# A change to a kernel

A Trainium2 kernel in raw Bass. Each change is traced through the code before it is run; then its result is given, and at the end why.

## The inputs

From the reference program:

~~~python
D_MODEL = 1024
BATCH = 1
SEQ = 512
DEPTH = 2
DEC_BATCH = 1
DEC_SEQ = 32
PAST_LEN = 256
CHUNK = 64
Q_BLOCK = 128
H_A = 4
D_A = D_MODEL // 16
DV_A = 2 * D_A
ATT_WIDTH = H_A * DV_A
H_M = 4
D_M = D_MODEL // 16
ML_WIDTH = H_M * D_M
CONV_CH = D_MODEL // 4
CONV_K = 3
MIX_WIDTH = ATT_WIDTH + ML_WIDTH + CONV_CH
H_X = 4
D_X = D_MODEL // H_X
N_MEM = 256
D_FF = -(-8 * D_MODEL // (3 * 256)) * 256
NUM_BUCKETS = 32
MAX_DISTANCE = 128
EPS = 1e-6
IN_WIDTHS = (H_A * 2 * D_A, H_A * 2 * D_A, H_A * DV_A, ML_WIDTH, ML_WIDTH, ML_WIDTH, ML_WIDTH, H_M, H_M, CONV_CH, CONV_CH, CONV_CH)
IN_COLS = sum(IN_WIDTHS)
kernel_name = 'hybrid_streaming_encoder_step'
~~~

## The kernel

This version passes the check below. Parts that the changes do not touch are left out, as marked.

~~~python
import math
from contextlib import ExitStack
import concourse.bass as bass
import numpy as np
from concourse import mybir
F32 = mybir.dt.float32
F32R = mybir.dt.float32r
I32 = mybir.dt.int32
ALU = mybir.AluOpType
ACT = mybir.ActivationFunctionType
AX = mybir.AxisListType
P = 128
D = 1024
KT = D // P
SEQ, DEC, PAST, N_MEM = 512, 32, 256, 256
DEPTH = 2
T = SEQ + DEC
HALF = T // 2
HALVES = ((0, HALF), (HALF, T))
H_A, D_A, DV_A = 4, 64, 128
H_M, D_M, L_M = 4, 64, 64
NC_M = SEQ // L_M + 1
TM = NC_M * L_M
HC = H_M * NC_M
H_X, D_X = 4, 256
D_FF = 2816
FT = D_FF // P
FFH = FT // 2
EPS = 1e-6
MASKED = -1e30
BIAS_SCALE = 8.0
NQ = SEQ // P
OFF = {}
# ... lines 34 to 38 left out
ML_FILL = [("qa", 1), ("ka", 1)]
ATT_FILL = [("va", 1), ("ck", 0), ("qa", 2), ("ka", 2), ("va", 2), ("qa", 3), ("ka", 3), ("va", 3),
            ("ck", 1), ("cv", 0), ("ck", 2), ("ck", 3), ("cv", 1)]
TAIL_FILL = [("ck", 4), ("ck", 5)]
CROSS_FILL = [[("cq", 2), ("cq", 3), ("cv", 2)], [("cq", 4), ("cq", 5), ("ck", 6), ("ck", 7)],
              [("cq", 6), ("cq", 7), ("cv", 3)]]
FINISHED = (4, 5, 0, 1, 2, 3)
KORD = (0, 1, 4, 5, 6, 7, 2, 3)
C_ID, C_ANTI, C_BLK, C_MASK, C_SEL, C_CHUNK, C_HOT = 0, 128, 256, 384, 448, 704, 713
C_ALL = C_HOT + 640
RAW, LA = 3, 1
NHL = LA + 1
# ... lines 51 to 72 left out
    units, tiles, steps = [], [], []
# ... lines 74 to 85 left out
        for n, (w, r0, nk, c0, k0) in enumerate(parts):
# ... lines 87 to 104 left out
        for n, (before, behind) in enumerate(phases):
# ... lines 106 to 170 left out
    def residual(kind, m0=0):
        for m in range(m0, KT):
            steps.extend(tile(kind, m))
            if m and kind != "down0":
                steps.append(("stat", (kind, m - 1)))
        if kind != "down0":
            steps.append(("stat", (kind, KT - 1)))
# ... lines 178 to 216 left out
def banks_of(kind, j):
    banks = {"params": (0,), "norm_sum": (2,), "norm": (2, 3), "rows_last": (1,), "rows_carry": (2,), "rows_turn": (0,),
             "ml_score": (0, 1, 2, 3), "ml_turn": (0, 1, 2, 3), "ml_state": (0, 2), "ml_out": (1, 3), "a_turn": (0, 1, 2, 3), "a_score": (0, 1), "a_prob": (2,), "a_mix": (3,),
             "mk_turn": (3,), "f_sum": (2,), "f_scale": (2, 3), "x_keys": (3,), "x_prob": (2,), "x_mix": (2, 3)}
    if kind == "x_score":
        return (job(j) % 2,)
    return banks.get(kind, ())
def job(j):
    return (NQ + 1) * j[0] + j[1]
class Plan:
    def __init__(self):
        self.units, self.tiles, self.steps, self.early = build_units()
# ... lines 229 to 240 left out
PLAN = Plan()
SUMS = [step for step in PLAN.steps if step[0] in ("norm_sum", "f_sum")]
INS = ["x_prompt", "x_sample", "mem_prompt", "cache_att_k", "cache_att_v", "cache_mem_k", "cache_mem_v",
# ... lines 244 to 246 left out
OUTS = [("y_prompt", (1, SEQ, D)), ("y_sample", (1, DEC, D)),
# ... lines 248 to 254 left out
EVEN_ODD = ((0, D_M), (D_M, P))
def ml_blocks(b):
    return [(b, c) for c in range(NC_M - 1)] if b < 2 else [(0, NC_M - 1), (1, NC_M - 1)]
def att_shape(i):
    return (P, P * i, P * (i + 1)) if i < NQ else (DEC, SEQ, PAST + DEC)
def hybrid_streaming_encoder_step(nc, dram, out):
    ctx = ExitStack()
    with ctx:
        ctx.enter_context(nc.allow_non_contiguous_dma(reason="a few short rows of parameters and states"))
        def sb(name, shape, dt=F32):
            return ctx.enter_context(nc.sbuf_tensor(name, shape, dt))
        def sem(name):
            return ctx.enter_context(nc.semaphore(name))
# ... lines 268 to 270 left out
        raw = sb("raw", [P, RAW, KT, P])
# ... lines 272 to 275 left out
        bias8 = sb("bias8", [P, H_A, SEQ])
        const = sb("const", [P, C_HOT])
# ... lines 278 to 312 left out
        def region(name, shape, dt=F32, at=None):
            words = int(np.prod(shape[1:]))
            if at is None:
                at = top[0]
                top[0] += (words + 7) // 8 * 8
            assert at + words <= size, (name, at + words, size)
            return nc.alloc_sbuf_tensor_at(name, shape, dt, offset=base + 4 * at)
        FW = FFH * T
# ... lines 321 to 384 left out
        hot = region("hot", [32, 640])
        rb = region("rb", [32, H_A])
        trow = region("trow", [H_A, 640])
        y_st = region("y_st", [P, NQ + 1, D], at=0)
        y_tmp = region("y_tmp", [P, 2, T], at=(NQ + 1) * D)
        g_next, g_cross, g_ffn = par[:, 0:8], par[:, 8:16], par[:, 16:24]
        g_att, g_ml, w_conv = par[:, 24:28], par[:, 28:30], par[:, 30:36]
        def bank(name):
            return ctx.enter_context(nc.psum_tensor(name, [P, 512], F32))
        proj = [[bank(f"proj{s}{h}") for h in range(2)] for s in range(2)]
        wk = [bank(f"work{b}") for b in range(4)]
        raw_in = [sem(f"raw_in{r}") for r in range(RAW)]
        split_hi, split_lo = sem("split_hi"), sem("split_lo")
        unit_done = sem("unit_done")
        slot_free = [sem(f"slot_free{s}") for s in range(2)]
        full = [sem(f"full{b}") for b in range(4)]
        free = [sem(f"free{b}") for b in range(4)]
        params_in, bias_in, rows_spread = sem("params_in"), sem("bias_in"), sem("rows_spread")
        root_ready = sem("root_ready")
# ... lines 404 to 423 left out
        sems = [*raw_in, split_hi, split_lo, unit_done, *slot_free, *full, *free, params_in, bias_in, rows_spread, root_ready, xn_hi_s, xn_lo_s, xg_hi_s, xg_lo_s, sq_ready, sq_added, head_sq, pads_set,
                o_sig, biased, ls_in, ls_out, scan_done, carry_done, gate_in, gate_exp, diag_done, conv_done, lam_sums,
                lam_exp, lam_done, ml_exp, ml_dec, ml_h, *past_in, a_neg, a_exp, a_ready, *xmem_in, x_negd, x_exp, x_ready,
                xo_hi_s, hid_in, g_act_s, hid_hi_s, hid_lo_s, k_stored, mk_stored, mv_stored, *v_stored, stored, own_dve,
                own_act]
        units, tiles, steps = PLAN.units, PLAN.tiles, PLAN.steps
        def mixers_stored(e):
            e.wait_ge(stored, 16 * 10)
            e.wait_ge(k_stored, 32 * H_A)
            for r in range(2):
                e.wait_ge(v_stored[r], 32 * (H_A // 2))
        def head_tile(k):
            return att_o[:, k, :] if k < H_A else mq[:, k - H_A, 0:T] if k < 6 else oc[:, k - 6, :]
        def next_operand(name):
            return {"out": (g_cross, xg_hi, xg_lo), "co": (g_ffn, xg_hi, xg_lo), "down1": (g_next, xn_hi, xn_lo)}[name]
        def stat_at(j):
            return KT * ("out", "co", "down1").index(j[0]) + j[1]
        def to_split(n, a, b):
            pair = units[n]["kind"] in ("out", "co")
            if pair and units[n]["j"] == 0 and b == KT:
                return [n + LA + 1]
            return [n + LA] if a == 0 and not (pair and units[n]["j"] == 1) else []
        def memory_stored(e):
            e.wait_ge(mk_stored, 16 * H_X)
            e.wait_ge(mv_stored, 16)
        def wide(w):
            return w.rearrange("p k c -> p (k c)").rearrange("p (k c) -> p k c", c=2 * P)
        def token_sums(pe, bank, x, columns):
            n = columns.shape[-1]
            for t in range(NQ):
                nc.tensor.matmul(bank[:, n * t:n * t + n], x[:, P * t:P * t + P], columns, start=True, stop=True)
            return nc.tensor.matmul(bank[0:DEC, n * NQ:n * NQ + n], x[:, SEQ:T], columns, start=True, stop=True)
        def inverse_root(v, settle, n):
            x, w, r = ms[:, 0:n], ms_work[:, 0:n], root[:, 0:n]
            settle(v.tensor_scalar(w.bitcast(I32), x.bitcast(I32), 1, None, ALU.logical_shift_right))
            settle(v.tensor_scalar(r.bitcast(I32), w.bitcast(I32), -1, 0x5F3759DF, ALU.mult, ALU.add))
            for step in range(3):
                settle(v.tensor_tensor(w, x, r, ALU.mult))
                settle(v.scalar_tensor_tensor(out=w, in0=w, scalar=-0.5, in1=r, op0=ALU.mult, op1=ALU.mult))
                last = v.scalar_tensor_tensor(out=r, in0=w, scalar=1.5, in1=r, op0=ALU.add, op1=ALU.mult)
                if step < 2:
                    settle(last)
            return last
        def tile_full(e, kind, j):
            e.wait_ge(unit_done, PLAN.tile_of[kind, j][1] + 1)
        def tile_read(e, kind, j):
            n = PLAN.tile_of[kind, j][0]
            e.wait_ge(slot_free[n % 2], PLAN.slot_freed[n])
        def bank_full(e, kind, j, b):
            e.wait_ge(full[b], PLAN.fills[kind, j, b])
        def bank_read(e, kind, j, b):
            e.wait_ge(free[b], PLAN.fills[kind, j, b])
        def banks_free(e, kind, j, banks=None):
            for b in banks_of(kind, j) if banks is None else banks:
                if PLAN.filled_before[kind, j][b]:
                    e.wait_ge(free[b], PLAN.filled_before[kind, j][b])
        names = ("p_id", "p_small", "p_tab", "p_m", "p_row", "p_hk", "p_set", "p_gt", "p_gc", "p_xs", "p_xsc", "p_xt", "p_xc",
                 "p_sq", "p_add", "p_xh", "p_tr", "p_tc", "p_mt", "p_mh", "p_ml", "p_bm", "p_bc")
        (p_id, p_small, p_tab, p_m, p_row, p_hk, p_set, p_gt, p_gc, p_xs, p_xsc, p_xt, p_xc,
         p_sq, p_add, p_xh, p_tr, p_tc, p_mt, p_mh, p_ml, p_bm, p_bc) = (sem(n) for n in names)
        p_x = [sem(f"p_x{h}") for h in range(2)]
        mem_bank = (proj[0][1], proj[1][1], wk[1], wk[3])
        bias_bank = (wk[0], wk[2], proj[0][0], proj[1][0])
        with nc.Block() as block:
            @block.sync
            def _(sp):
                x = dram["x_prompt"].rearrange("o (t p) d -> p (o t) d", p=P)
                sp.dma_start(const[:, 0:P], dram["consts"][:, 0:P]).then_inc(p_id, 16)
                sp.dma_start(g_in[:], dram["norm_mix"][0].rearrange("(k p) -> k p", p=P)).then_inc(p_small, 16)
                sp.dma_start(x_in[0:DEC, NQ, :], dram["x_sample"][0]).then_inc(p_small, 16)
                for h in range(2):
                    c = slice(D // 2 * h, D // 2 * (h + 1))
                    sp.dma_start(x_in[:, 0:NQ, c], x[:, :, c]).then_inc(p_x[h], 16)
                sp.dma_start(hot[:], dram["consts"][0:32, C_HOT:C_ALL]).then_inc(p_tab, 16)
                sp.dma_start(rb[:], dram["rel_bias"]).then_inc(p_tab, 16)
                sp.dma_start(const[:, P:C_HOT], dram["consts"][:, P:C_HOT]).then_inc(p_tab, 16)
                sp.dma_start(m_in[:], dram["mem_prompt"].rearrange("o (t p) d -> p (o t) d", p=P)).then_inc(p_m, 16)
                sp.wait_ge(p_tc, 2)
                sp.dma_start(dram["by_distance"], trow[:]).then_inc(p_row, 16)
                sp.wait_ge(p_row, 16)
                shifted = bass.AP(tensor=dram["by_distance"].tensor, offset=0, ap=[[1, P], [640, H_A], [1, SEQ]])
                sp.dma_start(hankel[:], shifted).then_inc(p_hk, 16)
            @block.tensor
            def _(pe):
                tp = nc.tensor.transpose
                pe.wait_ge(p_id, 16)
                pe.wait_ge(p_small, 32)
                tp(wk[2][:, 0:KT], g_in[:], ident[0:KT, 0:KT]).then_inc(p_gt, 1)
                for k in range(KT):
                    last = tp(wk[0][:, DEC * k:DEC * k + DEC], x_in[0:DEC, NQ, P * k:P * k + P], ident[0:DEC, 0:DEC])
                last.then_inc(p_xs, 1)
                for k in range(KT):
                    if k % (KT // 2) == 0:
                        pe.wait_ge(p_x[k // (KT // 2)], 16)
                    if k >= 2:
                        pe.wait_ge(p_xc, k - 1)
                    for t in range(NQ):
                        last = tp(proj[k % 2][0][:, P * t:P * t + P], x_in[:, t, P * k:P * k + P], ident)
                    last.then_inc(p_xt, 1)
                    if k == 3:
                        pe.wait_ge(p_tab, 48)
                        nc.tensor.matmul(wk[1][0:H_A, 0:512], rb[:], hot[:, 0:512], start=True, stop=True).then_inc(p_tr, 1)
                        nc.tensor.matmul(wk[3][0:H_A, 0:P], rb[:], hot[:, 512:640], start=True, stop=True).then_inc(p_tr, 1)
                pe.wait_ge(p_m, 16)
                pe.wait_ge(p_tc, 2)
                for n in range(KT // 2):
                    for k in (0, 1):
                        for t in range(2):
                            last = tp(mem_bank[n][:, N_MEM * k + P * t:N_MEM * k + P * t + P],
                                      m_in[:, t, P * (2 * n + k):P * (2 * n + k) + P], ident)
                    last.then_inc(p_mt, 1)
                pe.wait_ge(p_hk, 16)
                pe.wait_ge(p_xc, KT)
                for h in range(H_A):
                    nc.tensor.matmul(bias_bank[h][:], const[:, C_ANTI:C_ANTI + P], hankel[:, h, :], start=True, stop=True).then_inc(p_bm, 1)
            @block.scalar
            def _(act):
                af = nc.scalar.activation
                act.wait_ge(p_xsc, 1)
                act.wait_ge(p_gc, 1)
                for k in range(KT):
                    act.wait_ge(p_xt, k + 1)
                    af(xT[:, k, 0:SEQ], proj[k % 2][0][:], ACT.Copy).then_inc(p_xc, 1)
                    act.wait_ge(p_xc, k + 1)
                    if k >= 3:
                        act.wait_ge(p_add, k - 2)
                    af(sq[:, k % 2, :] if k else ssum[:], xT[:, k, :], ACT.Square).then_inc(p_sq, 1)
                    af(xn_hi[:, k, :], xT[:, k, :], ACT.Copy, scale=g_first[:, k:k + 1]).then_inc(p_xh, 1)
                for n in range(KT // 2):
                    act.wait_ge(p_mt, n + 1)
                    af(mem_hi[:, 2 * n:2 * n + 2, :], mem_bank[n][:].rearrange("p (k t) -> p k t", k=2), ACT.Copy).then_inc(p_mh, 1)
                for h in range(H_A):
                    act.wait_ge(p_bm, h + 1)
                    af(bias8[:, h, :], bias_bank[h][:], ACT.Copy, scale=BIAS_SCALE).then_inc(p_bc, 1)
            @block.gpsimd
            def _(pool):
                nc.gpsimd.memset(w_hi[:, 0].bitcast(F32), 0.0)
                nc.gpsimd.memset(w_lo[:, 0].bitcast(F32), 0.0)
                nc.gpsimd.memset(ones[:], 1.0).then_inc(p_set, 1)
            @block.vector
            def _(dve):
                v = nc.vector
                v.memset(ms[:], 1.0)
                v.memset(one_t[:], 1.0)
                dve.wait_ge(p_gt, 1)
                v.tensor_copy(g_first[:], wk[2][:, 0:KT]).then_inc(p_gc, 1)
                dve.wait_ge(p_xs, 1)
                v.tensor_copy(xT[:, :, SEQ:T], wk[0][:, 0:KT * DEC].rearrange("p (k t) -> p k t", k=KT)).then_inc(p_xsc, 1)
                dve.wait_ge(p_gc, 1)
                for k in range(KT):
                    if k == 4:
                        dve.wait_ge(p_tr, 1)
                        v.tensor_copy(trow[:, 0:512], wk[1][0:H_A, 0:512]).then_inc(p_tc, 1)
                        dve.wait_ge(p_tr, 2)
                        v.tensor_copy(trow[:, 512:640], wk[3][0:H_A, 0:P]).then_inc(p_tc, 1)
                    dve.wait_ge(p_xh, k + 1)
                    v.scalar_tensor_tensor(out=xn_lo[:, k, :], in0=xT[:, k, :], scalar=g_first[:, k:k + 1],
                                           in1=xn_hi[:, k, :].bitcast(F32), op0=ALU.mult, op1=ALU.subtract)
                    if k:
                        dve.wait_ge(p_sq, k + 1)
                        if k >= 2:
                            dve.wait_ge(p_add, k - 1)
                        v.tensor_tensor(ssum[:], ssum[:], sq[:, k % 2, :], ALU.add).then_inc(p_add, 1)
                for n in range(KT // 2):
                    dve.wait_ge(p_mh, n + 1)
                    v.tensor_tensor(mem_lo[:, 2 * n:2 * n + 2, :], mem_bank[n][:].rearrange("p (k t) -> p k t", k=2),
                                    mem_hi[:, 2 * n:2 * n + 2, :].bitcast(F32), ALU.subtract).then_inc(p_ml, 1)
                dve.wait_ge(p_bc, H_A)
                v.memset(bias8[0:64, :, SEQ - 64:SEQ], MASKED)
        nc.all_engine_barrier()
        with nc.Fori(0, DEPTH) as L:
            with nc.Block() as block:
                @block.sync
                def _(sp):
                    def load(dst, src, s):
                        sp.dma_start(dst, src).then_inc(s, 16)
                    def weights(n):
                        if n < len(units):
                            u, r = units[n], n % RAW
                            if n >= RAW:
                                sp.wait_ge(split_lo, n - RAW + 1)
                            w = of(u["w"]).rearrange("l (k p) n -> p (l k) n", p=P)
                            dst = wide(raw[:, r]) if u["m"] > P else raw[:, r, 0:u["nk"], 0:u["m"]]
                            load(dst, w[:, u["r0"]:u["r0"] + u["nk"], u["c0"]:u["c0"] + u["m"]], raw_in[r])
                    def of(name):
                        return dram[name][bass.ds(L, 1)]
                    def to(name):
                        return out[name][bass.ds(L, 1)]
                    def load_past(h):
                        r = h % 2
                        load(past_k[:, r], of("cache_att_k").rearrange("l b (t p) h d -> p (l b t) h d", p=P)[:, :, h, :], past_in[r])
                        load(past_v[:, r], of("cache_att_v").rearrange("l b (t p) h d -> p (l b t) h d", p=P)[:, :, h, :], past_in[r])
                    def load_memory(h):
                        r = h % 2
                        load(xk_raw[:, r], of("cache_mem_k").rearrange("l b (t p) h d -> p (l b t) h d", p=P)[:, :, h, :], xmem_in[r])
                        load(xv[:, r], of("cache_mem_v").rearrange("l b (t p) h d -> p (l b t) h d", p=P)[:, :, h, :], xmem_in[r])
                    weights(0)
                    load(gb[:], of("mlstm_gate_bias").rearrange("l q h -> h (l q)"), bias_in)
                    weights(1)
                    weights(2)
                    for n, (name, k) in enumerate((("norm_next", 8), ("norm_cross", 8), ("norm_ffn", 8), ("norm_att_heads", 4), ("norm_mlstm_heads", 2))):
                        r0 = (0, 8, 16, 24, 28)[n]
                        load(par_in[r0:r0 + k, :], of(name).rearrange("l (k p) -> (l k) p", p=P), params_in)
                    load(par_in[30:36, :], of("conv_w").rearrange("l j (k p) -> (l j k) p", p=P), params_in)
                    load(lam_in[:], of("lambda_params").rearrange("l j d -> l (j d)").broadcast_to([P, 256]), params_in)
                    load(lam_c[:], of("lam_consts").broadcast_to([P, 2]), params_in)
# ... lines 630 to 694 left out
                            bank_read(sp, kind, j, 3)
                            load(to("p_mem_k").rearrange("l b (t p) h d -> p (l b t) h d", p=P)[:, :, j, :], mk_st[:], mk_stored)
                        elif kind == "x_mix" and j[1] == 1 and j[0] + 2 < H_X:
                            bank_full(sp, kind, j, 3)
                            bank_full(sp, kind, j, 2)
                            load_memory(j[0] + 2)
                    sp.wait_ge(stored, 16 * n_stored)
                    sp.wait_ge(k_stored, 32 * H_A)
                    sp.wait_ge(mk_stored, 16 * H_X)
                    sp.wait_ge(mv_stored, 16)
                    for r in range(2):
                        sp.wait_ge(v_stored[r], 32 * (H_A // 2))
                @block.tensor
                def _(pe):
# ... lines 709 to 729 left out
                    def project(n, k_from, k_to):
                        u = units[n]
                        kind, t = u["kind"], u["tile"]
                        if k_from == 0:
                            pe.wait_ge(split_lo, n + 1)
                            if u["first"] and t >= 2:
                                pe.wait_ge(slot_free[t % 2], PLAN.slot_freed[t - 2])
# ... lines 737 to 762 left out
                    for kind, j in steps:
# ... lines 764 to 791 left out
                        elif kind == "rows_last":
                            pe.wait_ge(scan_done, 1)
                            mm(wk[1][0:1, 0:HC], rows[:, 3, 63:64], ident[0:HC, 0:HC], start=True, stop=True)
                            mm(wk[1][0:1, 64:64 + HC], rows[:, 6, 63:64], ident[0:HC, 0:HC], start=True, stop=True).then_inc(full[1], 1)
                        elif kind == "rows_carry":
                            pe.wait_ge(carry_done, 1)
                            mm(wk[2][0:HC, 0:1], rown[0:1, 0:HC], one_t[0:1, 0:1], start=True, stop=True).then_inc(full[2], 1)
                        elif kind == "rows_turn":
                            pe.wait_ge(gate_exp, 3)
# ... lines 801 to 806 left out
                            def spread(bank, q, more):
                                if j < 2:
                                    return mm(bank[:, 0:w], const[0:HC, C_SEL + P * j:C_SEL + P * j + P],
                                              diag[:, q, 0:8, :], start=True, stop=not more)
                                for n in range(2):
                                    last = mm(bank[:, L_M * n:L_M * n + L_M], const[0:HC, C_SEL + P * n:C_SEL + P * n + P],
                                              diag[:, q, 8, :], start=True, stop=not more)
                                    if more:
                                        last = mm(bank[:, L_M * n:L_M * n + L_M], ident, const[:, C_MASK:C_MASK + L_M],
                                                  start=False, stop=True)
                                return last
# ... lines 818 to 937 left out
                        elif kind == "f_sum":
                            pe.wait_ge(head_sq, FINISHED.index(j) + 1)
                            token_sums(pe, wk[2], sq[:, 0, :], ones[:, 0:1] if j < H_A else const[:, C_BLK:C_BLK + P:D_M]).then_inc(full[2], 1)
                        elif kind == "x_keys":
                            pe.wait_ge(xmem_in[j % 2], 32 * (j // 2 + 1))
# ... lines 943 to 978 left out
                def _(act):
                    af = nc.scalar.activation
                    own = [0]
                    def settle(ins):
                        own[0] += 1
                        ins.then_inc(own_act, 1)
                        act.wait_ge(own_act, own[0])
                    def split(n):
                        if n < len(units):
                            act.wait_ge(raw_in[n % RAW], 16 * (n // RAW + 1))
                            if n >= NHL:
                                act.wait_ge(unit_done, n - NHL + 1)
                            u = units[n]
                            if u["kind"] == "gates":
                                src = raw[:, n % RAW, :, 0:8].rearrange("p k (q h) -> p k q h", q=2)
                                dst = w_hi[:, n % NHL, :, 0:64].rearrange("p k (q h) -> p k q h", q=2)[:, :, :, 0:H_M]
                                for q in range(2):
                                    last = af(dst[:, :, q, :], src[:, :, q, :], ACT.Copy)
                                last.then_inc(split_hi, 1)
                            else:
                                nt = u["nk"] * u["m"] // P
                                af(w_hi[:, n % NHL, 0:nt, :], raw[:, n % RAW, 0:nt, :], ACT.Copy).then_inc(split_hi, 1)
                    def evacuate(n):
                        u = units[n]
# ... lines 1003 to 1005 left out
                        if kind == "ck":
                            act.wait_ge(unit_done, n + 1)
                            af(mkT[:, j, :], proj[u["slot"]][0][:, 0:N_MEM], ACT.Copy).then_inc(slot_free[u["slot"]], 1)
                        elif kind == "cv":
                            act.wait_ge(unit_done, n + 1)
                            for tt in range(2):
                                af(mv[:, tt, D_X * j:D_X * j + D_X], proj[u["slot"]][tt][:, 0:D_X], ACT.Copy).then_inc(slot_free[u["slot"]], 1)
                        elif (kind, j) == ("o", 1):
                            tile_read(act, "o", 0)
# ... lines 1015 to 1021 left out
                        elif kind == "up":
                            act.wait_ge(hid_in, j + 1)
                            af(hid_hi[:, j % FFH, :], hid[:, j % 2, :], ACT.Copy).then_inc(hid_hi_s, 1)
                    for n in range(LA):
                        split(n)
                    for kind, j in steps:
# ... lines 1028 to 1036 left out
                        elif kind == "norm":
                            bank_full(act, kind, j, 2)
                            af(rstd[:, SEQ:T], wk[2][:, 0:DEC], ACT.Copy).then_inc(free[2], 1)
                            bank_full(act, kind, j, 3)
                            af(rstd[:, 0:SEQ], wk[3][:], ACT.Copy).then_inc(free[3], 1)
                        elif kind == "stat":
                            (name, k), g, hi, q = j, *next_operand(j[0])[:2], stat_at(j)
# ... lines 1044 to 1049 left out
                            else:
                                if k >= 3 or q >= KT:
                                    act.wait_ge(sq_added, (KT - 1) * (q // KT) + max(k - 2, 0))
                                af(sq[:, k % 2, :], xT[:, k, :], ACT.Square).then_inc(sq_ready, 1)
                            af(hi[:, k, :], xT[:, k, :], ACT.Copy, scale=g[:, k:k + 1]).then_inc(xg_hi_s, 1)
                        elif (kind, j) == ("rows_scan", 0):
                            act.wait_ge(ls_in, 1)
                            settle(af(rows[:, 2, :], rows[:, 2, :], ACT.Exp))
                            af(rows[:, 2, :], rows[:, 2, :], ACT.Ln, bias=one_t[0:HC, :]).then_inc(ls_out, 1)
                        elif kind == "rows_carry":
                            act.wait_ge(gate_in, 1)
                            af(rows[:, 9, :], rows[:, 7, :], ACT.Exp, bias=m36[:], scale=-1.0).then_inc(gate_exp, 1)
                            af(rows[:, 10, :], rows[:, 8, :], ACT.Exp, scale=-1.0).then_inc(gate_exp, 1)
                            af(rows[:, 11, :], rows[:, 4, :], ACT.Exp, bias=rows[:, 12, 63:64]).then_inc(gate_exp, 1)
                        elif kind == "lam":
                            act.wait_ge(lam_sums, 1)
                            af(lam_s[:], lam_s[:], ACT.Exp).then_inc(lam_exp, 1)
                        elif kind == "ml_score":
# ... lines 1068 to 1070 left out
                            bank_full(act, kind, j, 2)
                            af(fl[:, 0:w, :], wk[2][:, 0:L_M * w].rearrange("p (n t) -> p n t", t=L_M), ACT.Copy).then_inc(free[2], 1)
                        elif kind == "ml_turn":
                            per = len(ml_blocks(j)) // 2
                            for b in range(2):
                                bank_full(act, kind, j, b)
                                src = wk[b][0:L_M, 0:P * per].rearrange("p (n e v) -> p n e v", e=2, v=D_M)
                                af(v_ml[0:D_M, per * b:per * b + per, :], src[:, :, 0, :], ACT.Copy)
                                af(v_ml[D_M:P, per * b:per * b + per, :], src[:, :, 1, :], ACT.Copy).then_inc(free[b], 1)
                        elif kind == "a_turn":
                            h, r = j, j % 2
# ... lines 1082 to 1085 left out
                            bank_full(act, kind, j, 1)
                            af(k_st[:, 0:NQ, :], wk[1][:].rearrange("p (t d) -> p t d", t=NQ), ACT.Copy).then_inc(free[1], 1)
                            bank_full(act, kind, j, 2)
                            af(vtok_a[0:DEC, r, NQ, :], wk[2][0:DEC, 0:P], ACT.Copy)
                            af(k_st[0:DEC, NQ, :], wk[2][0:DEC, P:2 * P], ACT.Copy).then_inc(free[2], 1)
                        elif kind == "a_exp":
                            m, q0, nk = att_shape(j[1])
# ... lines 1093 to 1155 left out
                def _(dve):
                    v = nc.vector
                    own = [0]
                    def settle(ins):
                        own[0] += 1
                        ins.then_inc(own_dve, 1)
                        dve.wait_ge(own_dve, own[0])
                    def split(n):
                        if n < len(units):
                            dve.wait_ge(split_hi, n + 1)
                            u, r, s = units[n], n % RAW, n % NHL
                            if u["kind"] == "gates":
                                for q in range(2):
                                    dst = slice(32 * q, 32 * q + H_M)
                                    last = v.tensor_tensor(w_lo[:, s, :, dst], raw[:, r, :, H_M * q:H_M * q + H_M],
                                                           w_hi[:, s, :, dst].bitcast(F32), ALU.subtract)
                                last.then_inc(split_lo, 1)
                            else:
                                nt = u["nk"] * u["m"] // P
                                v.tensor_tensor(w_lo[:, s, 0:nt, :], raw[:, r, 0:nt, :],
                                                w_hi[:, s, 0:nt, :].bitcast(F32), ALU.subtract).then_inc(split_lo, 1)
# ... lines 1177 to 1181 left out
                        def scaled(dst, by=1.0, rows=slice(0, P)):
                            for h, (a, b) in enumerate(HALVES):
                                src = proj[s][h][rows, 0:HALF]
                                if by == 1.0:
                                    last = v.tensor_tensor(dst[:, a:b], src, rstd[rows, a:b], ALU.mult)
                                else:
                                    last = v.scalar_tensor_tensor(out=dst[:, a:b], in0=src, scalar=by, in1=rstd[rows, a:b],
                                                                  op0=ALU.mult, op1=ALU.mult)
                                last.then_inc(slot_free[s], 1)
                            return last
# ... lines 1192 to 1258 left out
                    def roots(kind, j, width, heads):
                        n = (NQ + 1) * heads
                        m = n - heads
                        v.tensor_scalar(ms[:, 0:m], wk[2][:, 0:m], 1.0 / width, EPS, ALU.mult, ALU.add)
                        v.tensor_scalar(ms[0:DEC, m:n], wk[2][0:DEC, m:n], 1.0 / width, EPS, ALU.mult, ALU.add).then_inc(free[2], 1)
                        bank_read(dve, kind, j, 2)
                        inverse_root(v, settle, n).then_inc(root_ready, 1)
                    def scan(path, op):
                        for n, (a, b) in enumerate(zip(path, path[1:])):
                            d = 1 << n
                            v.tensor_copy(rows[:, b, 0:d], rows[:, a, 0:d])
                            settle(v.tensor_tensor(rows[:, b, d:L_M], rows[:, a, d:L_M], rows[:, a, 0:L_M - d], op))
                    for n in range(LA):
                        split(n)
                    for kind, j in steps:
# ... lines 1274 to 1324 left out
                            def at(o, c):
                                return rown[:, o:o + HC].rearrange("o (h c) -> o h c", c=NC_M)[:, :, c]
# ... lines 1327 to 1399 left out
                            def update(n, before, after, final):
                                for x, bk, c in ((0, 0, slice(L_M * n, L_M * n + L_M)), (1, 2, slice(n, n + 1))):
                                    if before is None:
                                        last = v.tensor_copy(after[x], wk[bk][:, c])
                                    else:
                                        last = v.scalar_tensor_tensor(out=after[x], in0=before[x], scalar=dec[:, n:n + 1],
                                                                      in1=wk[bk][:, c], op0=ALU.mult, op1=ALU.add)
                                    if final:
                                        last.then_inc(free[bk], 1)
                                if not final:
                                    settle(last)
# ... lines 1411 to 1417 left out
                        elif kind == "ml_out":
# ... lines 1419 to 1422 left out
                            settle(v.scalar_tensor_tensor(out=dn[:, 0:w, :], in0=ps[3], scalar=-1.0, in1=fl[:, 0:w, :],
                                                          op0=ALU.mult, op1=ALU.max))
                            v.tensor_tensor(dn[:, 0:w, :], dn[:, 0:w, :], ps[3], ALU.max).then_inc(free[3], 1)
                            bank_read(dve, kind, j, 3)
                            settle(v.reciprocal(dn[:, 0:w, :], dn[:, 0:w, :]))
# ... lines 1428 to 1444 left out
                        elif kind == "a_score":
# ... lines 1446 to 1453 left out
                            for c in range(2):
                                bank_full(dve, kind, j, c)
                                v.tensor_tensor_reduce(s_a[0:m, p2, c, 0:nk], wk[c][0:m, 0:nk], bs, D_A ** -0.5, -3e38,
                                                       ALU.add, ALU.max, s_max[0:m, p2, c:c + 1]).then_inc(free[c], 1)
                            for c in range(2):
                                bank_read(dve, kind, j, c)
# ... lines 1460 to 1477 left out
                        elif kind == "f_scale":
                            g = g_att[:, j:j + 1] if j < H_A else g_ml[:, j - H_A:j - H_A + 1]
                            for b, (c0, c1) in ((2, (SEQ, T)), (3, (0, SEQ))):
                                bank_full(dve, kind, j, b)
                                x = head_tile(j)[:, c0:c1]
                                v.scalar_tensor_tensor(out=x, in0=x, scalar=g, in1=wk[b][:, 0:c1 - c0], op0=ALU.mult, op1=ALU.mult).then_inc(free[b], 1)
                        elif kind == "f_split":
                            dve.wait_ge(xn_hi_s, KORD.index(j) + 1)
# ... lines 1486 to 1499 left out
                        elif kind == "x_mix":
                            k = 2 * j[0] + j[1]
                            dve.wait_ge(xo_hi_s, 2 * k + 1)
                            v.tensor_tensor(xn_lo[:, k, 0:SEQ], wk[3][:, 0:SEQ], xn_hi[:, k, 0:SEQ].bitcast(F32), ALU.subtract).then_inc(free[3], 1)
                            dve.wait_ge(xo_hi_s, 2 * k + 2)
                            v.tensor_tensor(xn_lo[:, k, SEQ:T], wk[2][:, 0:DEC], xn_hi[:, k, SEQ:T].bitcast(F32), ALU.subtract).then_inc(free[2], 1)
            nc.gpsimd.sem_clear(range(sems[0].num, sems[-1].num + 1))
            nc.all_engine_barrier()
        names = ("e_sum", "e_own", "e_root", "e_xg", "e_t", "e_y", "e_out")
        e_sum, e_own, e_root, e_xg, e_t, e_y, e_out = (sem(n) for n in names)
        with nc.Block() as block:
            @block.scalar
            def _(act):
                for k in range(KT):
                    if k >= 2:
                        act.wait_ge(e_t, k - 1)
                    nc.scalar.activation(y_tmp[:, k % 2, :], xT[:, k, :], ACT.Copy, scale=g_next[:, k:k + 1]).then_inc(e_xg, 1)
            @block.tensor
            def _(pe):
                token_sums(pe, wk[2], ssum, ones[:, 0:1]).then_inc(e_sum, 1)
                for k in range(KT):
                    pe.wait_ge(e_xg, k + 1)
                    if k >= 2:
                        pe.wait_ge(e_y, k - 1)
                    for t in range(NQ):
                        nc.tensor.transpose(proj[k % 2][0][:, P * t:P * t + P], y_tmp[:, k % 2, P * t:P * t + P], ident)
                    nc.tensor.transpose(wk[k % 2][0:DEC, 0:P], y_tmp[:, k % 2, SEQ:T], ident).then_inc(e_t, 1)
            @block.vector
            def _(dve):
                v = nc.vector
                own = [0]
                def settle(ins):
                    own[0] += 1
                    ins.then_inc(e_own, 1)
                    dve.wait_ge(e_own, own[0])
                dve.wait_ge(e_sum, 1)
                n = NQ + 1
                v.tensor_scalar(ms[:, 0:NQ], wk[2][:, 0:NQ], 1.0 / D, EPS, ALU.mult, ALU.add)
                settle(v.tensor_scalar(ms[0:DEC, NQ:n], wk[2][0:DEC, NQ:n], 1.0 / D, EPS, ALU.mult, ALU.add))
                settle(inverse_root(v, settle, n))
                for k in range(KT):
                    dve.wait_ge(e_t, k + 1)
                    c = slice(P * k, P * k + P)
                    v.tensor_scalar(y_st[0:DEC, NQ, c], wk[k % 2][0:DEC, 0:P], root[0:DEC, NQ:n], None, ALU.mult)
                    v.tensor_tensor(y_st[:, 0:NQ, c], proj[k % 2][0][:].rearrange("p (t d) -> p t d", t=NQ),
                                    root[:, 0:NQ, None].broadcast_to([P, NQ, P]), ALU.mult).then_inc(e_y, 1)
            @block.sync
            def _(sp):
                for n in range(2):
                    sp.wait_ge(e_y, KT // 2 * (n + 1))
                    c = slice(D // 2 * n, D // 2 * (n + 1))
                    sp.dma_start(out["y_prompt"].rearrange("o (t p) d -> p (o t) d", p=P)[:, :, c], y_st[:, 0:NQ, c]).then_inc(e_out, 16)
                    sp.dma_start(out["y_sample"][0][:, c], y_st[0:DEC, NQ, c]).then_inc(e_out, 16)
                sp.wait_ge(e_out, 64)
def kernel(**inputs):
    import concourse.bacc as bacc
    from concourse.bass_utils import run_bass_kernel_spmd
    nc = bacc.Bacc("TRN2", target_bir_lowering=False, num_devices=1)
    arrays, dram, out = {}, {}, {}
    consts, lam_consts = build_constants()
    given = {n: np.ascontiguousarray(inputs[n]) for n in INS} | {"consts": consts, "lam_consts": lam_consts}
    given["norm_next"] = np.concatenate([given["norm_mix"][1:], given["norm_final"][None]])
    for name, a in given.items():
        arrays[f"in_{name}"] = a
        dram[name] = nc.dram_tensor(f"in_{name}", a.shape, mybir.dt.from_np(a.dtype), kind="ExternalInput").ap()
    dram["by_distance"] = nc.dram_tensor("by_distance", (H_A, 640), F32).ap()
    for name, shape in OUTS:
        out[name] = nc.dram_tensor(f"out_{name}", shape, F32, kind="ExternalOutput").ap()
    hybrid_streaming_encoder_step(nc, dram, out)
    r = run_bass_kernel_spmd(nc, [arrays], core_ids=[0])
    return tuple(r.results[0][f"out_{name}"] for name, _ in OUTS)
~~~

## The check

Each version is built for the chip and then run in the instruction-level simulator with its race detector on. The run must end, and the outputs must be finite and agree with the reference within bounds. A version can fail by a data race, a semaphore race, a deadlock, NaN or inf, wrong values, a read of memory that it has not written, or a refusal by the build. The simulator fills memory that was never written with NaN and refuses most reads of bytes that still belong to an earlier tile.

## Change 1, to the kernel above

~~~diff
--- before.py
+++ after.py
@@ -393,6 +393,7 @@
             return ctx.enter_context(nc.psum_tensor(name, [P, 512], F32))
         proj = [[bank(f"proj{s}{h}") for h in range(2)] for s in range(2)]
         wk = [bank(f"work{b}") for b in range(4)]
+        ahead = [sem(f"ahead{r}") for r in range(RAW)]
         raw_in = [sem(f"raw_in{r}") for r in range(RAW)]
         split_hi, split_lo = sem("split_hi"), sem("split_lo")
         unit_done = sem("unit_done")
@@ -477,6 +478,11 @@
             for b in banks_of(kind, j) if banks is None else banks:
                 if PLAN.filled_before[kind, j][b]:
                     e.wait_ge(free[b], PLAN.filled_before[kind, j][b])
+        assert DEPTH == 2
+        def first_weights(sp, n, layer):
+            u = units[n]
+            w = dram[u["w"]][bass.ds(layer, 1)].rearrange("l (k p) n -> p (l k) n", p=P)
+            sp.dma_start(raw[:, n, 0:u["nk"], 0:u["m"]], w[:, :, u["c0"]:u["c0"] + u["m"]]).then_inc(ahead[n], 16)
         names = ("p_id", "p_small", "p_tab", "p_m", "p_row", "p_hk", "p_set", "p_gt", "p_gc", "p_xs", "p_xsc", "p_xt", "p_xc",
                  "p_sq", "p_add", "p_xh", "p_tr", "p_tc", "p_mt", "p_mh", "p_ml", "p_bm", "p_bc")
         (p_id, p_small, p_tab, p_m, p_row, p_hk, p_set, p_gt, p_gc, p_xs, p_xsc, p_xt, p_xc,
@@ -491,13 +497,15 @@
                 sp.dma_start(const[:, 0:P], dram["consts"][:, 0:P]).then_inc(p_id, 16)
                 sp.dma_start(g_in[:], dram["norm_mix"][0].rearrange("(k p) -> k p", p=P)).then_inc(p_small, 16)
                 sp.dma_start(x_in[0:DEC, NQ, :], dram["x_sample"][0]).then_inc(p_small, 16)
+                sp.dma_start(hot[:], dram["consts"][0:32, C_HOT:C_ALL]).then_inc(p_tab, 16)
+                sp.dma_start(rb[:], dram["rel_bias"]).then_inc(p_tab, 16)
                 for h in range(2):
                     c = slice(D // 2 * h, D // 2 * (h + 1))
                     sp.dma_start(x_in[:, 0:NQ, c], x[:, :, c]).then_inc(p_x[h], 16)
-                sp.dma_start(hot[:], dram["consts"][0:32, C_HOT:C_ALL]).then_inc(p_tab, 16)
-                sp.dma_start(rb[:], dram["rel_bias"]).then_inc(p_tab, 16)
-                sp.dma_start(const[:, P:C_HOT], dram["consts"][:, P:C_HOT]).then_inc(p_tab, 16)
+                sp.dma_start(const[:, P:C_HOT], dram["consts"][:, P:C_HOT]).then_inc(p_hk, 16)
                 sp.dma_start(m_in[:], dram["mem_prompt"].rearrange("o (t p) d -> p (o t) d", p=P)).then_inc(p_m, 16)
+                for n in range(RAW):
+                    first_weights(sp, n, 0)
                 sp.wait_ge(p_tc, 2)
                 sp.dma_start(dram["by_distance"], trow[:]).then_inc(p_row, 16)
                 sp.wait_ge(p_row, 16)
@@ -512,6 +520,9 @@
                 for k in range(KT):
                     last = tp(wk[0][:, DEC * k:DEC * k + DEC], x_in[0:DEC, NQ, P * k:P * k + P], ident[0:DEC, 0:DEC])
                 last.then_inc(p_xs, 1)
+                pe.wait_ge(p_tab, 32)
+                nc.tensor.matmul(wk[1][0:H_A, 0:512], rb[:], hot[:, 0:512], start=True, stop=True).then_inc(p_tr, 1)
+                nc.tensor.matmul(wk[3][0:H_A, 0:P], rb[:], hot[:, 512:640], start=True, stop=True).then_inc(p_tr, 1)
                 for k in range(KT):
                     if k % (KT // 2) == 0:
                         pe.wait_ge(p_x[k // (KT // 2)], 16)
@@ -520,10 +531,6 @@
                     for t in range(NQ):
                         last = tp(proj[k % 2][0][:, P * t:P * t + P], x_in[:, t, P * k:P * k + P], ident)
                     last.then_inc(p_xt, 1)
-                    if k == 3:
-                        pe.wait_ge(p_tab, 48)
-                        nc.tensor.matmul(wk[1][0:H_A, 0:512], rb[:], hot[:, 0:512], start=True, stop=True).then_inc(p_tr, 1)
-                        nc.tensor.matmul(wk[3][0:H_A, 0:P], rb[:], hot[:, 512:640], start=True, stop=True).then_inc(p_tr, 1)
                 pe.wait_ge(p_m, 16)
                 pe.wait_ge(p_tc, 2)
                 for n in range(KT // 2):
@@ -532,7 +539,7 @@
                             last = tp(mem_bank[n][:, N_MEM * k + P * t:N_MEM * k + P * t + P],
                                       m_in[:, t, P * (2 * n + k):P * (2 * n + k) + P], ident)
                     last.then_inc(p_mt, 1)
-                pe.wait_ge(p_hk, 16)
+                pe.wait_ge(p_hk, 32)
                 pe.wait_ge(p_xc, KT)
                 for h in range(H_A):
                     nc.tensor.matmul(bias_bank[h][:], const[:, C_ANTI:C_ANTI + P], hankel[:, h, :], start=True, stop=True).then_inc(p_bm, 1)
@@ -552,9 +559,6 @@
                 for n in range(KT // 2):
                     act.wait_ge(p_mt, n + 1)
                     af(mem_hi[:, 2 * n:2 * n + 2, :], mem_bank[n][:].rearrange("p (k t) -> p k t", k=2), ACT.Copy).then_inc(p_mh, 1)
-                for h in range(H_A):
-                    act.wait_ge(p_bm, h + 1)
-                    af(bias8[:, h, :], bias_bank[h][:], ACT.Copy, scale=BIAS_SCALE).then_inc(p_bc, 1)
             @block.gpsimd
             def _(pool):
                 nc.gpsimd.memset(w_hi[:, 0].bitcast(F32), 0.0)
@@ -570,12 +574,11 @@
                 dve.wait_ge(p_xs, 1)
                 v.tensor_copy(xT[:, :, SEQ:T], wk[0][:, 0:KT * DEC].rearrange("p (k t) -> p k t", k=KT)).then_inc(p_xsc, 1)
                 dve.wait_ge(p_gc, 1)
+                dve.wait_ge(p_tr, 1)
+                v.tensor_copy(trow[:, 0:512], wk[1][0:H_A, 0:512]).then_inc(p_tc, 1)
+                dve.wait_ge(p_tr, 2)
+                v.tensor_copy(trow[:, 512:640], wk[3][0:H_A, 0:P]).then_inc(p_tc, 1)
                 for k in range(KT):
-                    if k == 4:
-                        dve.wait_ge(p_tr, 1)
-                        v.tensor_copy(trow[:, 0:512], wk[1][0:H_A, 0:512]).then_inc(p_tc, 1)
-                        dve.wait_ge(p_tr, 2)
-                        v.tensor_copy(trow[:, 512:640], wk[3][0:H_A, 0:P]).then_inc(p_tc, 1)
                     dve.wait_ge(p_xh, k + 1)
                     v.scalar_tensor_tensor(out=xn_lo[:, k, :], in0=xT[:, k, :], scalar=g_first[:, k:k + 1],
                                            in1=xn_hi[:, k, :].bitcast(F32), op0=ALU.mult, op1=ALU.subtract)
@@ -588,6 +591,9 @@
                     dve.wait_ge(p_mh, n + 1)
                     v.tensor_tensor(mem_lo[:, 2 * n:2 * n + 2, :], mem_bank[n][:].rearrange("p (k t) -> p k t", k=2),
                                     mem_hi[:, 2 * n:2 * n + 2, :].bitcast(F32), ALU.subtract).then_inc(p_ml, 1)
+                for h in range(H_A):
+                    dve.wait_ge(p_bm, h + 1)
+                    v.tensor_scalar(bias8[:, h, :], bias_bank[h][:], BIAS_SCALE, None, ALU.mult).then_inc(p_bc, 1)
                 dve.wait_ge(p_bc, H_A)
                 v.memset(bias8[0:64, :, SEQ - 64:SEQ], MASKED)
         nc.all_engine_barrier()
@@ -617,10 +623,7 @@
                         r = h % 2
                         load(xk_raw[:, r], of("cache_mem_k").rearrange("l b (t p) h d -> p (l b t) h d", p=P)[:, :, h, :], xmem_in[r])
                         load(xv[:, r], of("cache_mem_v").rearrange("l b (t p) h d -> p (l b t) h d", p=P)[:, :, h, :], xmem_in[r])
-                    weights(0)
                     load(gb[:], of("mlstm_gate_bias").rearrange("l q h -> h (l q)"), bias_in)
-                    weights(1)
-                    weights(2)
                     for n, (name, k) in enumerate((("norm_next", 8), ("norm_cross", 8), ("norm_ffn", 8), ("norm_att_heads", 4), ("norm_mlstm_heads", 2))):
                         r0 = (0, 8, 16, 24, 28)[n]
                         load(par_in[r0:r0 + k, :], of(name).rearrange("l (k p) -> (l k) p", p=P), params_in)
@@ -698,6 +701,9 @@
                             bank_full(sp, kind, j, 3)
                             bank_full(sp, kind, j, 2)
                             load_memory(j[0] + 2)
+                    for n in range(RAW):
+                        sp.wait_ge(split_lo, max(m for m in range(len(units)) if m % RAW == n) + 1)
+                        first_weights(sp, n, DEPTH - 1 - L)
                     sp.wait_ge(stored, 16 * n_stored)
                     sp.wait_ge(k_stored, 32 * H_A)
                     sp.wait_ge(mk_stored, 16 * H_X)
@@ -985,7 +991,10 @@
                         act.wait_ge(own_act, own[0])
                     def split(n):
                         if n < len(units):
-                            act.wait_ge(raw_in[n % RAW], 16 * (n // RAW + 1))
+                            if n < RAW:
+                                act.wait_ge(ahead[n], (L + 1) * 16)
+                            else:
+                                act.wait_ge(raw_in[n % RAW], 16 * (n // RAW))
                             if n >= NHL:
                                 act.wait_ge(unit_done, n - NHL + 1)
                             u = units[n]
@@ -1503,6 +1512,7 @@
                             v.tensor_tensor(xn_lo[:, k, 0:SEQ], wk[3][:, 0:SEQ], xn_hi[:, k, 0:SEQ].bitcast(F32), ALU.subtract).then_inc(free[3], 1)
                             dve.wait_ge(xo_hi_s, 2 * k + 2)
                             v.tensor_tensor(xn_lo[:, k, SEQ:T], wk[2][:, 0:DEC], xn_hi[:, k, SEQ:T].bitcast(F32), ALU.subtract).then_inc(free[2], 1)
+            assert {q.num for q in sems} == set(range(sems[0].num, sems[-1].num + 1))
             nc.gpsimd.sem_clear(range(sems[0].num, sems[-1].num + 1))
             nc.all_engine_barrier()
         names = ("e_sum", "e_own", "e_root", "e_xg", "e_t", "e_y", "e_out")
@@ -1551,6 +1561,8 @@
                     sp.dma_start(out["y_prompt"].rearrange("o (t p) d -> p (o t) d", p=P)[:, :, c], y_st[:, 0:NQ, c]).then_inc(e_out, 16)
                     sp.dma_start(out["y_sample"][0][:, c], y_st[0:DEC, NQ, c]).then_inc(e_out, 16)
                 sp.wait_ge(e_out, 64)
+                for s in ahead:
+                    sp.wait_ge(s, 16 * (DEPTH + 1))
 def kernel(**inputs):
     import concourse.bacc as bacc
     from concourse.bass_utils import run_bass_kernel_spmd
~~~

### Trace

1. The diff, hunk by hunk.
 - Three semaphores `ahead[r]` are allocated just before `raw_in`.
 - `first_weights` is a DMA into `raw[:, n, 0:nk, 0:m]` that adds 16 to `ahead[n]`; `assert DEPTH == 2` is added.
 - Prologue SP: `hot` and `rb` go before `x_in`; `const[:, P:C_HOT]` signals `p_hk` instead of `p_tab`; three layer-0 weight loads follow `m_in`.
 - Prologue PE: the two `rb` x `hot` matmuls into `wk[1]` and `wk[3]` move before the k loop; waits become `p_tab` 32 and `p_hk` 32.
 - Prologue ACT loses the `bias8` copies; DVE gains them as `tensor_scalar`. The DVE `trow` copies move before its k loop.
 - Loop SP: `weights(0..2)` go; at the end there are waits on `split_lo` and loads for layer `DEPTH - 1 - L`.
 - Loop ACT: `split` waits on `ahead[n]` for n < 3, else on `raw_in` with one count fewer.
 - An assert on `sems`, and a closing wait of 48 on each `ahead`.

2. Is `ahead` cleared with the rest at the end of each layer? The clear covers `range(sems[0].num, sems[-1].num + 1)`, and `sems[0]` is `raw_in[0]`. `ahead` is created before it and is not in the list. The new assert requires the range to equal the listed numbers, so an accidental inclusion would stop the build. Lines 404 to 423, where the rest are created, are left out; nothing printed puts an unlisted semaphore among them. The `p_` and `e_` names are created later.

3. Values of `ahead[n]`: the prologue brings each to 16. Layer L=0 waits `(0 + 1) * 16` = 16. The end of L=0 issues one load: 32. L=1 waits 32. The end of L=1 adds 16: 48. The epilogue waits `16 * (DEPTH + 1)` = 48. Can two DMAs share the count in flight? The Trainium skill warns that two in-flight DMAs on one semaphore can satisfy a wait early. The second is issued only after SP sees `split_lo` for the slot's last unit; that follows ACT's wait of 16 for unit n through `split_hi` and DVE. The third follows the wait of 32 likewise. Each in-flight load is alone on its semaphore.

4. Layer index: L=0 loads layer 1, used by the next iteration. L=1 loads layer 0, in bounds and never consumed. Both `1 - L` and `(L + 1) * 16` are loop-variable expressions; `bass.ds(L, 1)` already takes one as an offset, and register expressions are lowered for the kernel. A register value as a wait threshold is new among the printed lines. The Trainium skill does not say whether it is taken; nothing printed shows a refusal.

5. `raw_in` counts. Unit n=3 is now the first load on `raw_in[0]`: 16, and `16 * (3 // 3)` = 16. Unit 4 on `raw_in[1]`: 16. Unit 6 is the second on `raw_in[0]`: 32 = `16 * (6 // 3)`. A middle unit 30 is the tenth: 160. The last follows the same rule. `weights(n)` for n >= 3 still waits `split_lo >= n - 2`; for n=3 that is 1, so unit 0 has been read from slot 0 by DVE, and by ACT before it. The calls for n >= 3 lie in left-out lines, which the diff does not alter.

6. Does the early reload overwrite raw data still being read? For each slot SP waits `max(m ...) + 1` on `split_lo`. DVE increments it on completion of the reading `tensor_tensor`, after `wait_ge(split_hi, m + 1)`, so ACT's read is complete as well. Earlier units of that slot come before it on the strict FIFO of DVE. The wait sits after the SP step loop, when every `weights` has been issued, so SP withholds nothing the other engines need for it. No cycle.

7. Shapes. `weights` for a narrow unit took `w[:, r0:r0 + nk, c0:c0 + m]` into `raw[:, r, 0:nk, 0:m]`; the new code takes all k rows. It agrees when r0 is 0 and nk covers the matrix: a 1024-row input projection gives 8 and 8. Would a first unit be wide? Wide `cv` units appear in `ATT_FILL` and later, after the ML work. `build_units` is partly left out, so units 0 to 2 cannot be listed; a mismatch would show as a shape refusal.

8. Does the prologue use `raw` for anything else? No printed prologue line names it. The overlay made by `region` has its `base` in left-out lines; `raw` is a separate `sb` tensor. The same point covers the last prefetch, in flight while `y_st` and `y_tmp` are written. No overlap is printed.

9. The bias table path. `hot` and `rb` give `p_tab` = 32, all that PE waits for. The removed third part, `const[:, P:C_HOT]`, is first needed by the `C_ANTI` matmul, which waits `p_hk` 32: 16 from `const` and 16 from `hankel`. Only both complete reach 32. Loop users of `const` come after that, across the barrier.

10. Banks of the moved matmuls: `wk[1]` and `wk[3]` are untouched before. PE next writes them as `mem_bank[2]` and `mem_bank[3]` after `p_tc` 2, that is after DVE read both. `wk[0]` and `wk[2]`, read by DVE at the time, are other banks. `trow` is written earlier than before; could its bytes hold something live? It is bump-allocated after `hot` and `rb`, and its old write at k == 4 did not wait for all x data to be consumed, so no printed overlay depends on the delay.

11. Prologue cycle: DVE waits `p_tr` before its first `p_xh`. PE's matmuls need `p_id`, `p_small` and `p_tab` only, all issued by SP without waits. SP's wait on `p_tc` follows every load, including the three weights. ACT waits `p_xsc`, given by DVE before `p_tr`. PE at k=2 waits `p_xc` 1, which ACT gives without DVE's k loop. At k=3 ACT waits `p_add` 1, which DVE reaches at its k=1. Progress holds.

12. `bias8` on DVE: fp32 PSUM input, one tensor input, SBUF output, immediate 8.0; legal. `p_bm >= h + 1` is given by PE in order. PE writes bank h+1 while DVE reads bank h, and the four banks are distinct. The PE's overwrite of `proj[0][0]`, `proj[1][0]`, `wk[0]` and `wk[2]` waits `p_xc` 8, after ACT's waits on `p_xsc` and `p_gc`. The memset overlapping `bias8` still waits `p_bc` 4, now from DVE's own completions, which orders the write-after-write. ACT's removed waits on `p_bm` protected only its own copies.

13. Weighing: no race, stall or wrong count follows from the printed lines. The riskiest new access is the reload of `raw[:, n]` at a layer's end, closed by `sp.wait_ge(split_lo, max(...) + 1)` and by ACT's `ahead[n]` wait of `(L + 1) * 16`. The remaining doubt is the builder's treatment of the register threshold and of `1 - L`, and the unseen unit shapes. The forecast is a pass.

Verdict before the run: it passes the check (chance of passing: 83 in 100).

### Result

The version passed the check.

## Why change 1 passed

A near version failed with a semaphore race:

~~~text
SemaphoreRace: Pool (I-11791) clears semaphore 103:ahead0 from 32 to 0 but is not ordered after these increments of it, which may then land after it:
  SP (I-1194) (incremented it to 32)
~~~

From that version to this one:

~~~diff
--- before.py
+++ after.py
@@ -394,6 +394,6 @@
         proj = [[bank(f"proj{s}{h}") for h in range(2)] for s in range(2)]
         wk = [bank(f"work{b}") for b in range(4)]
+        ahead = [sem(f"ahead{r}") for r in range(RAW)]
         raw_in = [sem(f"raw_in{r}") for r in range(RAW)]
-        ahead = [sem(f"ahead{r}") for r in range(RAW)]
         split_hi, split_lo = sem("split_hi"), sem("split_lo")
         unit_done = sem("unit_done")
@@ -1513,4 +1513,5 @@
                             dve.wait_ge(xo_hi_s, 2 * k + 2)
                             v.tensor_tensor(xn_lo[:, k, SEQ:T], wk[2][:, 0:DEC], xn_hi[:, k, SEQ:T].bitcast(F32), ALU.subtract).then_inc(free[2], 1)
+            assert {q.num for q in sems} == set(range(sems[0].num, sems[-1].num + 1))
             nc.gpsimd.sem_clear(range(sems[0].num, sems[-1].num + 1))
             nc.all_engine_barrier()
~~~

The riskiest access is the reload of `raw[:, n]` at the end of a layer. Its DMA may still be in flight when Pool runs `nc.gpsimd.sem_clear(range(sems[0].num, sems[-1].num + 1))`, because SP does not wait for it before the clear. So its semaphore must stay outside the cleared range.

The range runs by number from `sems[0]`, which is `raw_in[0]`, to the last listed semaphore, whatever the list holds in between. In the passing version `ahead` is allocated before `raw_in`, so its numbers lie outside, and its count carries over: 16, 32, 48 against ACT's `(L + 1) * 16` and the closing `16 * (DEPTH + 1)`.

In the near version `ahead` was allocated between `raw_in` and `split_hi`. It was not in `sems`, yet its numbers fell inside the range. The message shows this: Pool clears `103:ahead0` "from 32 to 0" and is not ordered after SP's increment that made it 32, the layer-end reload. The rule comes from the code and the message. The new assert checks it at build time.

The overwrite itself is held by `sp.wait_ge(split_lo, max(m for m in range(len(units)) if m % RAW == n) + 1)`: both readers of the slot's last unit are done first.

The trace in hindsight. The forecast was right. Step 2 decided it: it set the allocation order against the numeric range of the clear and used the assert as a guard, the very difference from the near version. Step 13 nonetheless named the `raw` overwrite as the riskiest access, not the clear.

Two wordings are too wide. Step 11 says that SP's wait on `p_tc` follows every load, yet the `hankel` load comes after it; the loads that PE needs before `p_tc` do precede the wait. Step 1 says that `hot` and `rb` go before `x_in`, yet the `x_sample` part of `x_in` is still loaded ahead of them.

Step 2 rested on left-out lines 404 to 423; the assert, which held at build, settles that. Step 7 could not list units 0 to 2, and step 13 left open the threshold `(L + 1) * 16` and the index `DEPTH - 1 - L`; the pass settles these for the builder and the simulator only. Step 8's overlay base is also unprinted. No run on a chip is shown.

To carry over. When a change lets a DMA's semaphore carry over a loop iteration whose end clears semaphores by number range, check where the new semaphore is allocated, since leaving it out of the list does not keep it out of the range.
